# A change to a kernel

A Trainium2 kernel in raw Bass. Each change is traced through the code before it is run; then its result is given, and at the end why.

## The inputs

From the reference program:

~~~python
D_MODEL = 1024
BATCH = 1
SEQ = 512
DEPTH = 2
HEAD_DIM = 64
N_GROUPS = D_MODEL // HEAD_DIM
N_MEM_HEADS = 4
N_MIX_HEADS = N_GROUPS - N_MEM_HEADS
D_MIX = N_MIX_HEADS * HEAD_DIM
D_MEM = N_MEM_HEADS * HEAD_DIM
CHUNK = 128
Q_BLOCK = 128
N_MEM_TOKENS = 256
D_FF = 4 * D_MODEL
N_A_LAYERS = DEPTH - DEPTH // 2
N_B_LAYERS = DEPTH // 2
DN_ALPHA = (2 * DEPTH) ** 0.25
DN_BETA = (8 * DEPTH) ** -0.25
LN_EPS = 1e-5
kernel_name = "yoco_gmlp_fox_memory_hybrid"
_drawn_inputs = setup_inputs
def setup_inputs(seed: int = 0) -> dict:
    key = jax.random.key(seed)
    ks = jax.random.split(key, 20)
    f32 = jnp.float32
    d = D_MODEL
    nrm = lambda k, shp: jax.random.normal(k, shp, f32)
    x = nrm(ks[0], (BATCH, SEQ, d))
    mem = nrm(ks[1], (BATCH, N_MEM_TOKENS, d))
    a_w_in = nrm(ks[2], (N_A_LAYERS, d, 2 * D_MIX + D_MEM)) * d ** -0.5
    a_sgu_ln_g = 1.0 + 0.02 * nrm(ks[3], (N_A_LAYERS, D_MIX))
    a_sgu_ln_b = 0.02 * nrm(ks[4], (N_A_LAYERS, D_MIX))
    a_w_s = nrm(ks[5], (N_A_LAYERS, N_MIX_HEADS, CHUNK, CHUNK)) * (0.5 * CHUNK ** -0.5)
    a_b_s = 1.0 + 0.02 * nrm(ks[6], (N_A_LAYERS, N_MIX_HEADS, CHUNK))
    kv_wk = nrm(ks[7], (d, D_MIX)) * d ** -0.5
    kv_wv = nrm(ks[8], (d, D_MIX)) * d ** -0.5 * DN_BETA
    kv_wf = nrm(ks[9], (d, N_MIX_HEADS)) * d ** -0.5
    kv_w = jnp.concatenate([kv_wk, kv_wv, kv_wf], axis=-1)
    kv_b_f = jnp.linspace(1.0, 6.0, N_MIX_HEADS, dtype=f32) + 0.01 * nrm(ks[10], (N_MIX_HEADS,))
    b_w_q = nrm(ks[11], (N_B_LAYERS, d, D_MIX + D_MEM)) * d ** -0.5
    mk = nrm(ks[12], (DEPTH, d, D_MEM)) * d ** -0.5
    mv = nrm(ks[13], (DEPTH, d, D_MEM)) * d ** -0.5 * DN_BETA
    mem_w_kv = jnp.concatenate([mk, mv], axis=-1)
    w_o = nrm(ks[14], (DEPTH, D_MIX + D_MEM, d)) * (D_MIX + D_MEM) ** -0.5 * DN_BETA
    ln_g = 1.0 + 0.02 * nrm(ks[15], (DEPTH, 2, d))
    ln_b = 0.02 * nrm(ks[16], (DEPTH, 2, d))
    w_up = nrm(ks[17], (DEPTH, d, D_FF)) * d ** -0.5
    w_down = nrm(ks[18], (DEPTH, D_FF, d)) * D_FF ** -0.5 * DN_BETA
    return {"x": x, "mem": mem, "a_w_in": a_w_in, "a_sgu_ln_g": a_sgu_ln_g,
            "a_sgu_ln_b": a_sgu_ln_b, "a_w_s": a_w_s, "a_b_s": a_b_s,
            "kv_w": kv_w, "kv_b_f": kv_b_f, "b_w_q": b_w_q, "mem_w_kv": mem_w_kv,
            "w_o": w_o, "ln_g": ln_g, "ln_b": ln_b, "w_up": w_up, "w_down": w_down}
def setup_inputs(seed=0):
    import zlib
    import numpy as np
    out = dict(_drawn_inputs(seed))
    spreads = {}
    factors = {'mem': 4.469, 'a_sgu_ln_g': 28.711, 'a_sgu_ln_b': 29.714, 'a_b_s': 8.0, 'mem_w_kv': 3.627}
    for name, (base, spread) in spreads.items():
        noise = np.random.default_rng([zlib.crc32(name.encode()), seed]).standard_normal(out[name].shape)
        drawn = base * np.exp(spread * noise) if base else spread * noise
        out[name] = __import__('jax').numpy.asarray(drawn.astype(out[name].dtype))
    for name, factor in factors.items():
        out[name] = (out[name] * factor).astype(out[name].dtype)
    return out
~~~

## The kernel

This version passes the check below. Parts that the changes do not touch are left out, as marked.

~~~python
from contextlib import ExitStack
import concourse.bass as bass
from concourse import mybir
from concourse.alu_op_type import AluOpType as ALU
ACT = mybir.ActivationFunctionType
AX = mybir.AxisListType
F32 = mybir.dt.float32
F32R = mybir.dt.float32r
P = 128
HALF = P // 2
MASKED = -1.0e37
LN_EPS = 1e-5
class Pos:
    def __init__(self, base, trip=None, step=0):
        self.base, self.trip, self.step = base, trip, step
    def at(self, off=0, mul=1):
        n = self.base * mul + off
        return n if self.trip is None else self.trip * (self.step * mul) + n
    def half(self, off=0):
        n = (self.base + off) // 2
        return n if self.trip is None else self.trip * (self.step // 2) + n
    def plus(self, off):
        return Pos(self.base + off, self.trip, self.step)
    def times(self, mul, off=0):
        return Pos(self.base * mul + off, self.trip, self.step * mul)
    @property
    def slot(self):
        return self.base % 2
def wait(engine, semaphore, value):
    if not (isinstance(value, int) and value <= 0):
        engine.wait_ge(semaphore, value)
def trunk_kernel(nc, x, mem, a_w_in, a_sgu_ln_g, a_sgu_ln_b, a_w_s, a_b_s, kv_w, kv_b_f, b_w_q,
                 mem_w_kv, w_o, ln_g, ln_b, w_up, w_down, out):
    _, T, D = x.shape
    M = mem.shape[1]
    KT = D // P
    TT = T // P
    MT = M // P
    HEADS = a_w_s.shape[1]
    PAIRS = HEADS // 2
    DMIX = HEADS * HALF
    MEMPAIRS = (D - DMIX) // P
    FF = w_up.shape[2]
    FT = FF // P // 2
# ... lines 45 to 52 left out
    B_WO, G_WO = [18, 114], [18, 104]
# ... lines 54 to 57 left out
    B_BQ, G_BQ = 94, 84
    B_FOX, G_FOX = 96, 86
    WHOLE = [4, 6, 4]
    G_LN = [G_WO[0], G_DN[0][1], G_WO[1]]
    SPLIT_UNITS = [24, 25, 90, 91, 120, 121]
    AHEAD_UNITS = [28, 29, 94, None, 124, 125]
# ... lines 64 to 70 stand in the diff
    H_MEM, H_MV, H_WS = [0, 24], [4, 28], 5
    H_STEP = [8, 13]
    Q_MEM, Q_AQ, Q_BQ = [0, 4], 2, 6
    ctx = ExitStack()
    with ctx:
# ... lines 76 to 79 left out
        base = [(nc.sbuf_base + 63) // 64 * 64]
        def put(name, shape, dtype, offset=None):
            size = 4
            for n in shape[1:]:
                size *= n
            if offset is None:
                offset = base[0]
                base[0] += (size + 63) // 64 * 64
            assert offset + size <= nc.sbuf_usable_end, (name, offset + size)
            return nc.alloc_sbuf_tensor_at(name, shape, dtype, offset=offset)
        K1 = 1024
# ... lines 91 to 97 left out
        mk_twice = put("mk_twice", [P, 2 * MEMPAIRS, M], F32R)
        mk_rest = put("mk_rest", [P, 2 * MEMPAIRS, M], F32R)
        mv_hi = put("mv_hi", [P, MT, MEMPAIRS * P], F32R)
        mv_lo = put("mv_lo", [P, MT, MEMPAIRS * P], F32R)
        ident = put("ident", [P, P], F32)
# ... lines 103 to 105 left out
        causal = put("causal", [P, P], F32)
        causal_r = put("causal_r", [P, P], F32R)
        head_rows = put("head_rows", [P, PAIRS], F32)
# ... lines 109 to 117 stand in the diff
        sgu_rstd = put("sgu_rstd", [P, TT], F32)
        wf_raw = put("wf_raw", [P, KT, HEADS], F32)
        wf_hi = put("wf_hi", [P, KT, HEADS], F32R)
        wf_lo = put("wf_lo", [P, KT, HEADS], F32R)
        bf_row = put("bf_row", [P, HEADS], F32)
        v_tmp = put("v_tmp", [P, 2, T], F32)
        probs = put("probs", [P, 2, T], F32)
        top = base[0] + (128 - base[0]) % 512
        mix_hi = put("mix_hi", [P, KT, T], F32R, top)
        mix_lo = put("mix_lo", [P, KT, T], F32R, top + 16 * K1)
        qm = put("qm", [P, 2 * MEMPAIRS, T], F32R, top + 32 * K1)
# ... lines 129 to 131 left out
        pa_hi = put("pa_hi", [P, 2, MT, T], F32R, A0 + 24 * K1)
        pa_lo = put("pa_lo", [P, 2, MT, T], F32R, A0 + 32 * K1)
# ... lines 134 to 151 left out
        v_hi = put("v_hi", [P, 2, TT, P], F32R, A0 + 32 * K1)
        v_lo = put("v_lo", [P, 2, TT, P], F32R, A0 + 36 * K1)
        B0 = A0 + 40 * K1
        pb_hi = [put("pb_hi0", [P, TT + 1, T], F32R, B0), put("pb_hi1", [P, TT, TT + 1, P], F32R, B0)]
# ... lines 156 to 161 stand in the diff
        tri_r = put("tri_r", [P, T], F32R, B0 + 26 * K1)
        f_log = put("f_log", [P, TT, HEADS], F32, B0 + 28 * K1)
        f_abs = put("f_abs", [P, TT, HEADS], F32, B0 + 28 * K1 + 256)
# ... lines 165 to 204 left out
        sc = [psum("sc0"), psum("sc1")]
        tr = [psum("tr0"), psum("tr1")]
        pv = [psum("pv0"), psum("pv1")]
# ... lines 208 to 213 left out
        proj_free = [sem("proj_free0"), sem("proj_free1")]
        qk_hi = sem("qk_hi")
        fox_q_hi, fox_k_hi, k_copied = sem("fox_q_hi"), sem("fox_k_hi"), sem("k_copied")
        tr_done, tr_hi, tr_free = sem("tr_done"), sem("tr_hi"), sem("tr_free")
# ... lines 218 to 229 left out
        sc_done, max_done, exp_done = sem("sc_done"), sem("max_done"), sem("exp_done")
        inv_done, probs_ready = sem("inv_done"), sem("probs_ready")
        pv_done, mix_hi_ready, mix_ready = sem("pv_done"), sem("mix_hi_ready"), sem("mix_ready")
        vt_done, vt_hi, vt_ready = sem("vt_done"), sem("vt_hi"), sem("vt_ready")
# ... lines 234 to 236 left out
        f_done, f_out, lf_zeroed, f_step, f_act, cum_done = sem("f_done"), sem("f_out"), sem("lf_zeroed"), sem("f_step"), sem("f_act"), sem("cum_done")
# ... lines 238 to 270 left out
        def part_g(n, h, j):
            return Pos(G_LN[n] + WHOLE[n] + h * (KT - WHOLE[n]) + j - WHOLE[n])
# ... lines 273 to 280 left out
        def gated(j, c):
            return v_tmp[:, c, 0:2 * P] if j % 2 else gate_even[:, c]
        def tr_index(s, u):
            return s.times(8, T_STEP[s.base >= STEP_B] + u)
# ... lines 285 to 316 stand in the diff
        @block.sync
        def _(sp):
            def load(b, source):
                wait(sp, w_split, b.at(-1))
# ... lines 321 to 376 left out
        def _(pe):
            def products(target, terms, start=True, stop=True):
                for n, (lhs, rhs) in enumerate(terms):
                    last = pe.matmul(target, lhs, rhs, start=start and n == 0,
                                     stop=stop and n == len(terms) - 1)
                return last
# ... lines 383 to 385 left out
            def project(b, g, hi, lo, columns=T, order=range(KT), ready=None, parts=(0, KT),
                        start=True, stop=True):
                bank = proj[g.slot]
                for n in range(*parts):
                    k = order[n]
                    if n == 0:
                        pe.wait_ge(w_split, b.at(1))
                        if start:
                            wait(pe, proj_free[g.slot], g.half())
                    if ready:
                        ready(n)
                    last = products(bank[:, 0:columns], block_terms(b, k, hi[:, k], lo[:, k]),
                                    start and n == 0, stop and n == KT - 1)
                if parts[1] == KT:
                    last.then_inc(w_used, 1)
            def project_part(b, g, hi, lo, h, order=range(KT), parts=(0, KT), start=True, stop=True):
                own = tokens(h)
                for n in range(*parts):
                    k = order[n]
                    if n == 0:
                        pe.wait_ge(w_split, b.at(1))
                        if start:
                            wait(pe, proj_free[g.slot], g.half())
                    last = products(proj[g.slot][:, 0:HT], block_terms(b, k, hi[:, k, own], lo[:, k, own]),
                                    start and n == 0, stop and n == KT - 1)
                if parts[1] == KT and h:
                    last.then_inc(w_used, 1)
                elif parts[1] == KT and stop:
                    last.then_inc(part_done, 1)
# ... lines 415 to 426 left out
            def memory_projection(layer, c, parts=(0, KT)):
                def ready(k):
                    if k % 2 == 0:
                        pe.wait_ge(tr_free, T_MEM[layer] + k // 2 + 1)
                project(Pos(B_MEM[layer][c]), Pos(G_MEM[layer][c]), mem_hi[layer], mem_lo[layer], M, parts=parts,
                        ready=ready if c == 0 else None)
            def memory_values(layer):
                for c in range(2, 4):
                    g = Pos(G_MEM[layer][c])
                    pe.wait_ge(proj_free[g.slot], g.half(2))
                transposes(Pos(T_MV[layer]), [v_tmp[:, c, m * P:(m + 1) * P] for m in range(MT) for c in range(2)])
            def scores(s, u):
                head, i, n = u // TT, u % TT, keys(s, u) * P
                here = slice(i * P, (i + 1) * P)
                wait(pe, exp_done, s.at(u - 1, 8))
                bank = sc[u % 2]
                if fox(s):
                    c = step_kind(s).slot
                    if u == 0:
                        g = step_kind(s).times(3, G_FOX)
                        for q in (g, g.plus(1)):
                            pe.wait_ge(proj_free[q.slot], Pos(q.base, q.trip, q.step).half(2))
                        pe.wait_ge(row_ready, step_kind(s).at(1))
                        pe.wait_ge(q_copied, step_kind(s).at(2, 2))
                        pe.wait_ge(k_copied, step_kind(s).at(2, 2))
# ... lines 452 to 473 stand in the diff
                tiles = TT if fox(s) else MT
                for j in range(tiles):
                    seen = slice(j * P if fox(s) else 0, T)
                    if fox(s):
                        vh, vl = v_hi[:, c, j], v_lo[:, c, j]
                    else:
                        vh, vl = mv_hi[:, j, c * P:(c + 1) * P], mv_lo[:, j, c * P:(c + 1) * P]
                    ph, pl = seen_places(s, head, j)
                    last = products(pv[head][:, seen], [(vh, ph), (vh, pl), (vl, ph)], j == 0, j == tiles - 1)
                last.then_inc(pv_done, 1)
            def turn_values(s, j):
                g = j.times(3, G_FOX + 2)
                pe.wait_ge(proj_free[g.slot], g.half(2))
                if s is not None:
                    pe.wait_ge(mix_ready, s.at(1, 2))
# ... lines 489 to 522 stand in the diff
            def project_two(b, g, n, between=None):
                blocks = (b, g), (b.plus(1), g.plus(1))
                def high(c, k, h):
                    (u, q), own = blocks[c], tokens(h)
                    wh, wl = weights(u)
                    if k == 0 and h == 0:
                        pe.wait_ge(w_split, u.at(1))
                        wait(pe, proj_free[q.slot], q.half())
# ... lines 531 to 548 left out
                for k in range(KT + 2):
                    if k < KT:
                        high(0, k, 1)
                        high(1, k, 1)
                    if k >= 2:
                        low(0, k - 2, 1)
# ... lines 555 to 583 stand in the diff
                        memory_transposes(1, j - 2)
                layer_sums(n, 0, True)
                part(4, 1, (0, 3))
                layer_sums(n, 0, False)
                part(4, 1, (3, KT - 1))
# ... lines 589 to 592 left out
            def shift_sum(n):
                pe.wait_ge(shift_ready, n + 1)
                products(sc[0][:, :], [(ones_r[:, :], shift_in[:, :])]).then_inc(shift_done, 1)
            def layer_sums(n, h, early):
                g = part_g(n, h, KT - 1)
                for bank, adds, sums, done, count, last_tile in (
# ... lines 599 to 604 left out
                    part = (sums if early else last_tile)[:, tokens(h)]
# ... lines 606 to 622 left out
            def row_terms(k, t, n):
                hi, lo = down_parts(k)
                own, part = slice(t * P, (t + 1) * P), slice(n * T, (n + 1) * T)
# ... lines 626 to 630 left out
            def down_rows():
# ... lines 632 to 644 left out
                for t in range(TT):
                    late = [(n, k) for n in range(2) for k in range(FT - LATE, FT)]
# ... lines 647 to 653 left out
            def feed_forward(layer):
                for half in range(2):
# ... lines 656 to 693 left out
                    if half:
                        n = 2 * layer + 1
                        def part(j, h, c, parts=(0, KT)):
# ... lines 697 to 800 left out
            pair_step(Pos(STEP_B), Pos(B_FOX), Pos(G_FOX), values=Pos(0))
            with pe.Fori(0, 2) as i:
                for j in range(2):
# ... lines 804 to 812 stand in the diff
        @block.scalar
        def _(act):
            def prepare(b):
                if b.trip is None and b.base >= B_DN[1][1] + 2 * KT:
                    return
                act.wait_ge(w_landed[b.slot], b.half(2) * 16)
                wait(act, w_used, space(b))
                act.copy(weights(b)[0], w_raw[:, b.slot]).then_inc(w_hi_ready, 1)
            def prepare_row(k):
# ... lines 822 to 827 left out
                act.copy(down_parts(k)[0], w_raw[:, b.slot].rearrange("p k n -> p (k n)")).then_inc(w_hi_ready, 1)
            def turned_hi(t, target, source=None):
                act.wait_ge(tr_done, t.at(1))
                act.copy(target, tr[t.slot][:, :] if source is None else source).then_inc(tr_hi, 1)
# ... lines 832 to 839 left out
            def plain(b, g, target, function=ACT.Copy):
                act.wait_ge(w_used, b.at(1))
                act.activation(target, proj[g.slot][:, 0:target.shape[-1]], function).then_inc(proj_free[g.slot], 1)
# ... lines 843 to 845 left out
            def memory_projection(layer, c):
# ... lines 847 to 850 left out
                else:
                    plain(b, g, v_tmp[:, c - 2, 0:M])
            def memory_queries(b, g, c):
                halves(b, g, [qm[own_rows(head), 2 * c + head, :] for head in range(2)], scale=SCALE)
            def memory_values(layer):
                turned_hi(Pos(T_MV[layer]), mv_hi[:, :, :], tr[T_MV[layer] % 2][:, :].rearrange("p (m c) -> p m c", m=MT))
            def exponentials(s, u):
# ... lines 858 to 866 stand in the diff
                n, t = keys(s, u), tr_index(s, u)
                turned_hi(t, turned_places(s, u)[0],
                          tr[t.slot][:, 0:n * P].rearrange("p (j t) -> p j t", j=n))
# ... lines 870 to 875 stand in the diff
                if s.base < STEP_B:
                    plain(b, g, u_t[:, g.base - G_AU, :])
                else:
                    plain(b, g, v_tmp[:, g.slot, :])
            def fox_head(b, g, c, head):
                j, rows = (g.base - G_FOX) // 3 % 2, own_rows(head)
# ... lines 882 to 884 left out
            def pair_step(s, b=None, g=None, values=None, late=None):
                mixing = b is not None and s.base < STEP_B
                reading = b is not None and s.base >= STEP_B
                for u in range(8):
                    if mixing and u in (0, 3, 6):
                        prepare(b.plus(u // 3 + 1))
                    if reading and u in (0, 4, 7):
                        prepare(b.plus((u + 2) // 3 + (u == 0)))
                    if late is not None and u == 1:
                        prepare(late)
                    if ahead(s):
                        exponentials(s, u)
                    if u >= 2:
                        turned_probs(s, u - 2)
                    if not ahead(s):
                        exponentials(s, u)
                    if mixing and u in (2, 5):
                        step_projection(s, b.plus(u // 3), g.plus(u // 3), u // 3)
                    if reading and u == 2:
                        for head in range(2):
                            fox_head(b, g, 0, head)
                    if reading and u in (5, 6):
                        fox_head(b.plus(1), g.plus(1), 1, u - 5)
                attended(s, 0)
                turned_probs(s, 6)
                turned_probs(s, 7)
                if b is not None:
                    step_projection(s, b.plus(2), g.plus(2), 2)
                attended(s, 1)
                if values is not None:
                    act.wait_ge(vt_done, values.at(1))
                    act.copy(v_hi[:, values.slot], pv[0][:, :].rearrange("p (t c) -> p t c", t=TT)).then_inc(vt_hi, 1)
            def squares(n, j, g):
                if j.base < 2:
                    act.wait_ge(shifted, 2 * n + j.base + 1)
                else:
                    act.wait_ge(proj_free[g.slot], g.half(2))
                    wait(act, sq_added, j.at(ADD0[n] - 1))
                act.activation(square[:, j.slot, :], x32_tile(j), ACT.Square).then_inc(sq_ready, 1)
            def part_squares(n, j, h):
                g, own = part_g(n, h, j), tokens(h)
                act.wait_ge(proj_free[g.slot], g.half(2))
                act.wait_ge(sq_added, added(n, j - 2, h if j - 2 >= WHOLE[n] else None))
                act.activation(square[:, j % 2, own], x32[:, j, own], ACT.Square).then_inc(sq_ready, 1)
            def shift_source(n, g):
                act.wait_ge(proj_free[g % 2], g // 2 + 1)
                act.copy(shift_in[:, :], x32[:, 0]).then_inc(shift_ready, 1)
            def root(n, h):
                own = slice(2 * h, 2 * h + 2)
                act.wait_ge(ln_step, 5 * (2 * n + h) + 3)
                act.activation(ln_sqrt[:, own], ln_var[:, own], ACT.Sqrt, bias=eps[:, 0:1]).then_inc(ln_root, 1)
# ... lines 936 to 1124 left out
            act.copy(tri_r[:, :], tri_f[:, :]).then_inc(tri_set, 1)
            act.wait_ge(f_step, 2)
            act.activation(f_exp[:, :, :], f_abs[:, :, :], ACT.Exp).then_inc(f_act, 1)
            act.wait_ge(f_act, 1)
            act.activation(f_ln[:, :, :], f_exp[:, :, :], ACT.Ln, bias=1.0).then_inc(f_act, 1)
            act.wait_ge(f_step, 4)
# ... lines 1131 to 1134 left out
            pair_step(Pos(STEP_B), Pos(B_FOX), Pos(G_FOX), values=Pos(0))
            act.wait_ge(cum_done, 1)
            act.copy(cum[:, :], sc[0][:, :]).then_inc(f_act, 1)
            with act.Fori(0, 2) as i:
                for j in range(2):
# ... lines 1140 to 1147 stand in the diff
            prepare(Pos(B_UP[1][0] + 2))
            finish(2, 1, range(KT))
            prepare(Pos(B_UP[1][0] + 3))
            feed_forward(1)
            for t in range(TT):
                act.wait_ge(y_step, 2 * t + 1)
                act.activation(y_root[:, t:t + 1], y_mv[:, t, 1:2], ACT.Sqrt, bias=eps[:, 0:1]).then_inc(y_rooted, 1)
# ... lines 1155 to 1157 left out
        def _(dve):
            def rest(target, whole, hi):
                return dve.tensor_tensor(target, whole, hi.bitcast(F32), ALU.subtract)
            def prepare(b):
# ... lines 1162 to 1165 left out
                rest(lo, w_raw[:, b.slot], hi).then_inc(w_split, 1)
# ... lines 1167 to 1174 left out
            def halves(g, q, targets, his, scale=1.0):
# ... lines 1176 to 1183 left out
                last.then_inc(proj_free[g.slot], 1)
            def memory_lo(layer, n):
                pair = slice(2 * n, 2 * n + 2)
                turned_lo(Pos(T_MEM[layer] + n), Pos(H_MEM[layer] + n), mem_lo[layer][:, pair], mem_hi[layer][:, pair],
                          tr[(T_MEM[layer] + n) % 2][:, :].rearrange("p (k m) -> p k m", k=2))
            def memory_keys(layer, c):
                halves(Pos(G_MEM[layer][c]), Pos(Q_MEM[layer] + c),
                       [mk_rest[own_rows(head), 2 * c + head, :] for head in range(2)],
                       [mk_twice[own_rows(head), 2 * c + head, :] for head in range(2)])
            def memory_queries(g, q, c):
                halves(g, q, [qm[other_rows(head), 2 * c + head, :] for head in range(2)],
                       [qm[own_rows(head), 2 * c + head, :] for head in range(2)], SCALE)
            def memory_values(layer):
                turned_lo(Pos(T_MV[layer]), Pos(H_MV[layer]), mv_lo[:, :, :], mv_hi[:, :, :],
# ... lines 1198 to 1208 stand in the diff
            def turned_probs(s, u):
                n, t = keys(s, u), tr_index(s, u)
                hi, lo = turned_places(s, u)
                turned_lo(t, hi_index(s, u), lo, hi,
# ... lines 1213 to 1220 stand in the diff
                dve.wait_ge(tr_free, Pos(0, i, 2).at(T_AV + 2) if i is not None else T_AV + PAIRS)
                for n in range(TT):
                    if i is None:
                        dve.bn_stats(sgu_stats[:, n, PAIRS // 2 - 1], z_nat[:, n, DMIX - 2 * P:DMIX]).then_inc(bn_counted, 1)
# ... lines 1225 to 1227 left out
            def gate_stats(n):
                dve.wait_ge(bn_counted, TT * (PAIRS // 2))
                dve.bn_aggr(sgu_mv[:, n], sgu_stats[:, n]).then_inc(bn_step, 1)
            def gate_scale(n):
# ... lines 1232 to 1234 left out
                dve.scalar_tensor_tensor(out=z_nat[:, n], in0=z_nat[:, n], scalar=sgu_mv[:, n, 0:1], in1=g_all[:, :],
                                         op0=ALU.subtract, op1=ALU.mult).then_inc(zn_ready, 1)
            def gate_root():
                dve.wait_ge(bn_root, 1)
                dve.reciprocal(sgu_rstd[:, :], sgu_root[:, :]).then_inc(bn_step, 1)
            def gate_norm(n):
                dve.wait_ge(bn_step, TT + 1)
                dve.wait_ge(zn_ready, n + 1)
                dve.scalar_tensor_tensor(out=z_nat[:, n], in0=z_nat[:, n], scalar=sgu_rstd[:, n:n + 1], in1=b_all[:, :],
                                         op0=ALU.mult, op1=ALU.add).then_inc(zg_ready, 1)
            def fox_query(pair, g, head):
                j, rows = pair.slot, own_rows(head)
                dve.wait_ge(fox_q_hi, pair.at(head + 1, 2))
                last = dve.scalar_tensor_tensor(out=qs[other_rows(head), j, head, :], in0=proj[g.slot][rows, :], scalar=SCALE,
                                                in1=qs[rows, j, head, :].bitcast(F32), op0=ALU.mult, op1=ALU.subtract)
                if head:
                    last.then_inc(proj_free[g.slot], 1)
            def fox_key(pair, g, head):
                j, rows = pair.slot, own_rows(head)
                dve.wait_ge(fox_k_hi, pair.at(head + 1, 2))
                last = rest(kc[rows, j, head, :], proj[g.slot][rows, :], ks[rows, j, head, :])
                if head:
                    last.then_inc(proj_free[g.slot], 1)
            def cum_rows(pair):
                dve.wait_ge(f_step, 6)
                for head in range(2):
                    rows = other_rows(head)
# ... lines 1262 to 1271 stand in the diff
                        row_max(s, u)
                    if mixing and u in (0, 3, 6):
                        prepare(b.plus(u // 3 + 1))
                    if reading and u in (0, 4):
                        prepare(b.plus(u // 4 + 1))
# ... lines 1277 to 1283 stand in the diff
                        turned_probs(s, u - 2)
                    if not ahead(s):
                        normalize(s, u)
                    if s.base == STEP_A and 1 <= u <= TT:
                        gate_norm(u - 1)
                    if reading and u in (2, 3):
# ... lines 1290 to 1302 stand in the diff
                if fox(s) and values is not None:
                    cum_rows(values)
                attended(s, 1)
                if values is not None:
                    dve.wait_ge(vt_hi, values.at(1))
                    rest(v_lo[:, values.slot], pv[0][:, :].rearrange("p (t c) -> p t c", t=TT),
                         v_hi[:, values.slot]).then_inc(vt_ready, 1)
            def residual(n, b, g, j, first=True, target=None):
                tile = x32_tile(j)
                dve.wait_ge(w_used, b.at(1))
                dve.scalar_tensor_tensor(out=tile if target is None else target, in0=tile, scalar=ALPHA if first else 1.0, in1=proj[g.slot][:, :],
                                         op0=ALU.mult, op1=ALU.add).then_inc(proj_free[g.slot], 1)
            def shift_tiles(n, g):
                for j in range(2):
                    dve.wait_ge(proj_free[j], g // 2 + 1)
                    dve.tensor_tensor(x32[:, j], x32[:, j], shift[:, :], ALU.subtract).then_inc(shifted, 1)
            def shifted_residual(n, b, g, j, first=True):
                tile = x32_tile(j)
                if first:
                    dve.scalar_tensor_tensor(out=tile, in0=tile, scalar=ALPHA, in1=shift[:, :],
                                             op0=ALU.mult, op1=ALU.subtract).then_inc(pre_shifted, 1)
# ... lines 1324 to 1327 left out
                dve.tensor_tensor(tile, tile, proj[g.slot][:, :], ALU.add).then_inc(proj_free[g.slot], 1)
# ... lines 1329 to 1374 left out
            def feed_forward(layer):
                for half in range(2):
                    def up(tile):
# ... lines 1378 to 1382 left out
                        raw, here = h_raw[:, tile.slot:tile.slot + 1, :], bass.ds(tile.at(), 1)
# ... lines 1384 to 1556 left out
            dve.wait_ge(f_step, 1)
            dve.scalar_tensor_tensor(out=f_abs[:, :, :], in0=f_log[:, :, :], scalar=-1.0, in1=f_log[:, :, :],
                                     op0=ALU.mult, op1=ALU.min).then_inc(f_step, 1)
            dve.tensor_scalar(f_neg[:, :, :], f_log[:, :, :], -1.0, 0.0, ALU.mult, ALU.max).then_inc(f_step, 1)
            dve.wait_ge(f_step, 3)
            dve.wait_ge(f_act, 2)
            dve.tensor_tensor(f_sp[:, :, :], f_ln[:, :, :], f_neg[:, :, :], ALU.add).then_inc(f_step, 1)
            dve.wait_ge(f_step, 4)
# ... lines 1565 to 1568 left out
            last.then_inc(f_step, 1)
            pair_step(Pos(STEP_B), Pos(B_FOX), Pos(G_FOX), values=Pos(0))
            dve.wait_ge(f_act, 4)
            for r in (32, 96):
                last = rest(cum[r:r + 32, :], sc[0][r:r + 32, :], cum[r:r + 32, :])
            last.then_inc(f_step, 1)
            cum_rows(Pos(0))
            with dve.Fori(0, 2) as i:
                for j in range(2):
# ... lines 1578 to 1585 stand in the diff
            feed_forward(1)
            dve.wait_ge(out_landed, 32)
            for t in range(TT):
                halves_of = [slice(c * T, (c + 1) * T) for c in range(2)]
# ... lines 1590 to 1595 left out
                for c, part in enumerate(halves_of):
                    dve.scalar_tensor_tensor(out=y_nat[:, t, part], in0=rows_of[t][c][:, :], scalar=y_mv[:, t, 0:1],
                                             in1=g_out[:, part], op0=ALU.subtract, op1=ALU.mult).then_inc(y_centred, 1)
                dve.wait_ge(y_rooted, t + 1)
                dve.reciprocal(y_rstd[:, t:t + 1], y_root[:, t:t + 1]).then_inc(y_step, 1)
                dve.wait_ge(y_step, 2 * t + 2)
                for c, part in enumerate(halves_of):
                    dve.wait_ge(y_centred, 2 * t + c + 1)
                    dve.scalar_tensor_tensor(out=y_nat[:, t, part], in0=y_nat[:, t, part], scalar=y_rstd[:, t:t + 1],
                                             in1=b_out[:, part], op0=ALU.mult, op1=ALU.add).then_inc(y_done, 1)
# ... lines 1606 to 1725 left out
~~~

## The check

Each version is built for the chip and then run in the instruction-level simulator with its race detector on. The run must end, and the outputs must be finite and agree with the reference within bounds. A version can fail by a data race, a semaphore race, a deadlock, NaN or inf, wrong values, a read of memory that it has not written, or a refusal by the build. The simulator fills memory that was never written with NaN and refuses most reads of bytes that still belong to an earlier tile.

## Change 1, to the kernel above

~~~diff
--- before.py
+++ after.py
@@ -64,7 +64,7 @@
     EARLY_UNITS = [26, 27, 28, 29, 30, 31, 92, 93, 94, 122, 123, 124, 125]
     PART0, SQ0, ADD0 = [0, 4, 6], [0, 12, 22], [0, 9, 16]
     HT = T // 2
-    STEP_A, STEP_B, STEP_FOX, STEP_LAST = 0, 2, 3, 9
+    STEP_A, STEP_B, STEP_FOX, STEP_LAST = 0, 2, 3, 8
     T_MEM, T_X, T_MV, T_AV, T_PAR, T_WS = [0, 39], 4, [12, 43], 13, 19, 20
     T_STEP = [23, 28]
     LATE = 4
@@ -109,9 +109,9 @@
         eps = put("eps", [P, 1], F32)
         par_raw = put("par_raw", [64, P], F32)
         par = put("par", [P, 64], F32)
-        neg_max = put("neg_max", [P, 8], F32)
-        row_sum = put("row_sum", [P, 8], F32)
-        inv_sum = put("inv_sum", [P, 8], F32)
+        neg_max = put("neg_max", [P, 16], F32)
+        row_sum = put("row_sum", [P, 16], F32)
+        inv_sum = put("inv_sum", [P, 16], F32)
         sgu_stats = put("sgu_stats", [P, TT, PAIRS // 2, 6], F32)
         sgu_mv = put("sgu_mv", [P, TT, 2], F32)
         sgu_root = put("sgu_root", [P, TT], F32)
@@ -156,6 +156,8 @@
         pb_lo = [put("pb_lo0", [P, TT + 1, T], F32R, B0 + 10 * K1), put("pb_lo1", [P, TT, TT + 1, P], F32R, B0 + 10 * K1)]
         pm_hi = put("pm_hi", [P, 2, MT, T], F32R, B0)
         pm_lo = put("pm_lo", [P, 2, MT, T], F32R, B0 + 10 * K1)
+        pn_hi = put("pn_hi", [P, 2, MT, T], F32R, top)
+        pn_lo = put("pn_lo", [P, 2, MT, T], F32R, top + 16 * K1)
         cum = put("cum", [P, T], F32R, B0 + 20 * K1)
         lf_hi = put("lf_hi", [P, TT, P], F32R, B0 + 22 * K1)
         lf_lo = put("lf_lo", [P, TT, P], F32R, B0 + 24 * K1)
@@ -285,32 +287,36 @@
         def hi_index(s, u):
             return s.times(8, H_STEP[s.base >= STEP_B] + u)
         def fox(s):
-            return STEP_FOX <= s.base < STEP_LAST
+            return STEP_FOX <= s.base <= STEP_LAST
+        def double(s):
+            return s.trip is None and s.base == STEP_B
         def step_kind(s):
-            return s.plus(-STEP_FOX) if fox(s) else Pos({0: 0, 1: 1, STEP_B: 0, STEP_LAST: 1}[s.base])
+            return s.plus(-STEP_FOX) if fox(s) else s
         def ahead(s):
-            return s.trip is None and s.base in (STEP_LAST - 1, STEP_LAST)
+            return s.trip is None and s.base == STEP_LAST
         def step_tile(s):
             return step_kind(s).at() if fox(s) else PAIRS + step_kind(s).at()
         def keys(s, u):
-            return u % TT + 1 if fox(s) else MT
+            return u % TT + 1 if fox(s) else 2 * MT if double(s) else MT
         def own_rows(head):
             return slice(head * HALF, (head + 1) * HALF)
         def other_rows(head):
             return own_rows(1 - head)
+        def double_places(pair):
+            return (pn_hi, pn_lo) if pair else (pm_hi, pm_lo)
         def turned_places(s, u):
             head, i, n = u // TT, u % TT, keys(s, u)
             here = slice(i * P, (i + 1) * P)
+            if double(s):
+                return [part[:, :, :, here].rearrange("p h j t -> p (h j) t") for part in double_places(head)]
             if not fox(s):
-                pair = (pm_hi, pm_lo) if s.base >= STEP_B else (pa_hi, pa_lo)
-                return [part[:, head, 0:n, here] for part in pair]
+                return [part[:, head, 0:n, here] for part in (pa_hi, pa_lo)]
             if head == 0:
                 return [part[0][:, 0:n, here] for part in (pb_hi, pb_lo)]
             return [part[1][:, TT - n:TT, n, :] for part in (pb_hi, pb_lo)]
         def seen_places(s, head, j):
             if not fox(s):
-                pair = (pm_hi, pm_lo) if s.base >= STEP_B else (pa_hi, pa_lo)
-                return [part[:, head, j, :] for part in pair]
+                return [part[:, head, j, :] for part in (pa_hi, pa_lo)]
             if head == 0:
                 return [part[0][:, j, j * P:T] for part in (pb_hi, pb_lo)]
             return [part[1][:, TT - 1 - j, j + 1:, :].rearrange("p b t -> p (b t)") for part in (pb_hi, pb_lo)]
@@ -452,22 +458,43 @@
                     products(bank[:, 0:n], [(qc[:, c, head, here], kc[:, c, head, 0:n])], stop=False)
                     products(bank[:, here], [(ident_r[:, :], causal_r[:, :])], start=False, stop=False)
                     last = products(bank[:, 0:n], [(qs[:, c, head, here], ks[:, c, head, 0:n])], start=False)
+                elif double(s):
+                    if u == 0:
+                        for q in range(MEMPAIRS):
+                            pe.wait_ge(proj_free[q], (G_BQ + q) // 2 + 1)
+                    for own in (2 * head, 2 * head + 1):
+                        last = products(bank[:, own % 2 * M:(own % 2 + 1) * M],
+                                        [(qm[:, own, here], mk_rest[:, own, :]), (qm[:, own, here], mk_twice[:, own, :])])
                 else:
                     own = step_kind(s).at(head, 2)
-                    if u == 0 and s.base in (STEP_A, STEP_B):
+                    if u == 0 and s.base == STEP_A:
                         for q in range(MEMPAIRS):
-                            pe.wait_ge(proj_free[q], ((G_AQ, G_BQ)[s.base == STEP_B] + q) // 2 + 1)
+                            pe.wait_ge(proj_free[q], (G_AQ + q) // 2 + 1)
                     last = products(bank[:, 0:n], [(qm[:, own, here], mk_rest[:, own, :]), (qm[:, own, here], mk_twice[:, own, :])])
                 last.then_inc(sc_done, 1)
             def turn(s, u):
                 pe.wait_ge(probs_ready, s.at(u + 1, 8))
                 tiles = [probs[:, u % 2, j * P:(j + 1) * P] for j in range(keys(s, u))]
                 transposes(tr_index(s, u), tiles[::-1] if fox(s) and u >= TT else tiles)
+            def attend_pair(s, pair):
+                pe.wait_ge(tr_free, tr_index(s, pair * TT + TT - 1).at(1))
+                wait(pe, mix_ready, s.at(pair - 1, 2))
+                ph, pl = double_places(pair)
+                own = slice(pair * P, (pair + 1) * P)
+                for head in range(2):
+                    if pair == 0 and head == 1:
+                        pe.wait_ge(f_step, 1)
+                    for j in range(MT):
+                        vh, vl = mv_hi[:, j, own], mv_lo[:, j, own]
+                        last = products(pv[head][:, :], [(vh, ph[:, head, j, :]), (vh, pl[:, head, j, :]), (vl, ph[:, head, j, :])],
+                                        j == 0, j == MT - 1)
+                last.then_inc(pv_done, 1)
             def attend(s, head):
+                if double(s):
+                    attend_pair(s, head)
+                    return
                 pe.wait_ge(tr_free, tr_index(s, head * TT + TT - 1).at(1))
                 wait(pe, mix_ready, s.at(head - 1, 2))
-                if s.base == STEP_B and head == 1:
-                    pe.wait_ge(f_step, 1)
                 c = step_kind(s).slot
                 if fox(s) and head == 0:
                     pe.wait_ge(vt_ready, step_kind(s).at(1))
@@ -489,34 +516,31 @@
                 for t in range(TT):
                     last = pe.transpose(pv[0][:, t * P:(t + 1) * P], v_tmp[:, g.slot, t * P:(t + 1) * P], ident[:, :])
                 last.then_inc(vt_done, 1)
-            def pair_step(s, b=None, g=None, values=None, extra=None, early=0, after=None):
+            def pair_step(s, b=None, g=None, values=None, extra=None):
                 at = [0, 5, 7] if s.base in (STEP_A, STEP_B) else [0, 3, 6]
                 at += [8, 11, 14, 16, 18, 19, 21, 24]
                 def filler(n):
                     if b is not None:
                         c = at[n] // KT
                         project(b.plus(c), g.plus(c), x_hi, x_lo, parts=(at[n] - c * KT, at[n + 1] - c * KT))
-                    elif extra and n in extra:
-                        out_start(1, *extra[n])
+                    elif extra:
+                        for part in extra.get(n, ()):
+                            out_start(1, *part)
                 for u in range(8):
                     filler(u)
-                    if u >= early and ahead(s):
+                    if ahead(s):
                         scores(s, u)
                     if u >= 2:
                         turn(s, u - 2)
                     if not ahead(s):
                         scores(s, u)
                 attend(s, 0)
-                if after:
-                    scores(after, 0)
                 turn(s, 6)
                 filler(8)
                 turn(s, 7)
                 if s.base == STEP_B:
                     cumulate()
                 filler(9)
-                if after:
-                    scores(after, 1)
                 attend(s, 1)
                 if values is not None:
                     turn_values(s, values)
@@ -555,29 +579,29 @@
                         if k >= 3:
                             low(1, k - 3, 1)
                 low(1, KT - 1, 1)
-            out_order = [[6, 7, 0, 1, 2, 3, 4, 5], [6, 0, 1, 2, 3, 4, 5, 7]]
+            out_order = [6, 7, 0, 1, 2, 3, 4, 5]
             def out_start(layer, c, n):
                 def ready(n):
                     if layer:
-                        pe.wait_ge(mix_ready, 2 * (STEP_B + n) + 2)
+                        pe.wait_ge(mix_ready, 2 * STEP_B + n + 1 if n < 2 else 2 * (STEP_FOX + n - 2) + 2)
                     elif n < 2:
                         pe.wait_ge(mix_ready, 2 * n + 2)
                     else:
                         pe.wait_ge(sgu_ready, 2 * (n - 1))
-                project(Pos(B_WO[layer] + c), Pos(G_WO[layer] + c), mix_hi, mix_lo, order=out_order[layer],
+                project(Pos(B_WO[layer] + c), Pos(G_WO[layer] + c), mix_hi, mix_lo, order=out_order,
                         ready=ready, parts=(n, n + 1))
             def out_projection(layer):
                 b, g, n = Pos(B_WO[layer]), Pos(G_WO[layer]), 2 * layer
-                project(b.plus(2), g.plus(2), mix_hi, mix_lo, order=out_order[layer], parts=(0, 5))
+                project(b.plus(2), g.plus(2), mix_hi, mix_lo, order=out_order, parts=(0, 5))
                 shift_sum(n)
-                project(b.plus(2), g.plus(2), mix_hi, mix_lo, order=out_order[layer], parts=(5, KT))
+                project(b.plus(2), g.plus(2), mix_hi, mix_lo, order=out_order, parts=(5, KT))
                 if layer == 0:
                     memory_transposes(1, 0)
-                project(b.plus(3), g.plus(3), mix_hi, mix_lo, order=out_order[layer])
+                project(b.plus(3), g.plus(3), mix_hi, mix_lo, order=out_order)
                 if layer == 0:
                     memory_transposes(1, 1)
                 def part(j, h, parts=(0, KT)):
-                    project_part(b.plus(j), part_g(n, h, j), mix_hi, mix_lo, h, out_order[layer], parts)
+                    project_part(b.plus(j), part_g(n, h, j), mix_hi, mix_lo, h, out_order, parts)
                 for j in range(4, KT):
                     part(j, 0)
                     if layer == 0 and j < 6:
@@ -804,9 +828,9 @@
                     pair_step(Pos(STEP_FOX + j, i, 2), Pos(B_FOX + 3 * (j + 1), i, 6),
                               Pos(G_FOX + 3 * (j + 1), i, 6), values=Pos(j + 1, i, 2))
             pair_step(Pos(7), Pos(B_FOX + 15), Pos(G_FOX + 15), values=Pos(5))
-            pair_step(Pos(8), extra={0: (0, 0), 1: (0, 1), 3: (1, 0), 5: (0, 2), 9: (1, 1)}, after=Pos(STEP_LAST))
-            pair_step(Pos(STEP_LAST), extra={0: (1, 2), 2: (0, 3), 4: (1, 3), 6: (0, 4), 8: (0, 5)}, early=2)
-            for c, n in ((0, 6), (1, 4), (0, 7), (1, 5), (1, 6), (1, 7)):
+            pair_step(Pos(STEP_LAST), extra={0: [(0, 0)], 1: [(0, 1)], 2: [(0, 2)], 3: [(0, 3)], 4: [(1, 0)], 5: [(0, 4)], 6: [(1, 1)],
+                                             7: [(1, 2)], 8: [(0, 5), (1, 3)], 9: [(0, 6), (1, 4)]})
+            for c, n in ((1, 5), (1, 6), (0, 7), (1, 7)):
                 out_start(1, c, n)
             out_projection(1)
             feed_forward(1)
@@ -858,9 +882,14 @@
                 n = keys(s, u) * P
                 if ahead(s) and u >= 2:
                     act.wait_ge(tr_done, tr_index(s, u - 2).at(1))
-                elif s.base == STEP_LAST:
-                    act.wait_ge(tr_done, tr_index(Pos(s.base - 1), u + 6).at(1))
                 act.wait_ge(max_done, s.at(u + 1, 8))
+                if double(s):
+                    for head in range(2):
+                        own, column = slice(head * M, (head + 1) * M), slice(2 * u + head, 2 * u + head + 1)
+                        last = act.activation(probs[:, u % 2, own], sc[u % 2][:, own], ACT.Exp, bias=neg_max[:, column],
+                                              accum_out=row_sum[:, column])
+                    last.then_inc(exp_done, 1)
+                    return
                 act.activation(probs[:, u % 2, 0:n], sc[u % 2][:, 0:n], ACT.Exp, bias=neg_max[:, u:u + 1],
                                accum_out=row_sum[:, u:u + 1]).then_inc(exp_done, 1)
             def turned_probs(s, u):
@@ -870,6 +899,11 @@
             def attended(s, head):
                 rows = slice(head * HALF, (head + 1) * HALF)
                 act.wait_ge(pv_done, s.at(head + 1, 2))
+                if double(s):
+                    for part in range(2):
+                        last = act.copy(mix_hi[own_rows(part), PAIRS + head, :], pv[part][own_rows(part), :])
+                    last.then_inc(mix_hi_ready, 1)
+                    return
                 act.copy(mix_hi[rows, bass.ds(step_tile(s), 1), :], pv[head][rows, :].rearrange("p (a t) -> p a t", a=1))\
                     .then_inc(mix_hi_ready, 1)
             def step_projection(s, b, g, c):
@@ -1140,8 +1174,7 @@
                     pair_step(Pos(STEP_FOX + j, i, 2), Pos(B_FOX + 3 * (j + 1), i, 6),
                               Pos(G_FOX + 3 * (j + 1), i, 6), values=Pos(j + 1, i, 2))
             pair_step(Pos(7), Pos(B_FOX + 15), Pos(G_FOX + 15), values=Pos(5))
-            pair_step(Pos(8), late=Pos(B_WO[1] + 1))
-            pair_step(Pos(STEP_LAST))
+            pair_step(Pos(STEP_LAST), late=Pos(B_WO[1] + 1))
             out_projection(1)
             act.dma_start(g_out[:, :], ln_g[1, 1:2, :].broadcast_to([P, D])).then_inc(out_landed, 16)
             act.dma_start(b_out[:, :], ln_b[1, 1:2, :].broadcast_to([P, D])).then_inc(out_landed, 16)
@@ -1198,11 +1231,23 @@
                           tr[T_MV[layer] % 2][:, :].rearrange("p (m c) -> p m c", m=MT))
             def row_max(s, u):
                 dve.wait_ge(sc_done, s.at(u + 1, 8))
+                if double(s):
+                    dve.tensor_reduce(neg_max[:, 2 * u:2 * u + 2], sc[u % 2][:, :].rearrange("p (h m) -> p h m", h=2), AX.X, ALU.max,
+                                      negate=True).then_inc(max_done, 1)
+                    return
                 dve.tensor_reduce(neg_max[:, u:u + 1], sc[u % 2][:, 0:keys(s, u) * P], AX.X, ALU.max,
                                   negate=True).then_inc(max_done, 1)
             def normalize(s, u):
                 own = probs[:, u % 2, 0:keys(s, u) * P]
                 dve.wait_ge(exp_done, s.at(u + 1, 8))
+                if double(s):
+                    dve.reciprocal(inv_sum[:, 2 * u:2 * u + 2], row_sum[:, 2 * u:2 * u + 2]).then_inc(inv_done, 1)
+                    dve.wait_ge(inv_done, s.at(u + 1, 8))
+                    for head in range(2):
+                        part = probs[:, u % 2, head * M:(head + 1) * M]
+                        last = dve.tensor_scalar(part, part, inv_sum[:, 2 * u + head:2 * u + head + 1], None, ALU.mult)
+                    last.then_inc(probs_ready, 1)
+                    return
                 dve.reciprocal(inv_sum[:, u:u + 1], row_sum[:, u:u + 1]).then_inc(inv_done, 1)
                 dve.wait_ge(inv_done, s.at(u + 1, 8))
                 dve.tensor_scalar(own, own, inv_sum[:, u:u + 1], None, ALU.mult).then_inc(probs_ready, 1)
@@ -1213,8 +1258,13 @@
                           tr[t.slot][:, 0:n * P].rearrange("p (j t) -> p j t", j=n))
             def attended(s, head):
                 rows = slice(head * HALF, (head + 1) * HALF)
+                dve.wait_ge(mix_hi_ready, s.at(head + 1, 2))
+                if double(s):
+                    for part in range(2):
+                        last = rest(mix_lo[own_rows(part), PAIRS + head, :], pv[part][own_rows(part), :], mix_hi[own_rows(part), PAIRS + head, :])
+                    last.then_inc(mix_ready, 1)
+                    return
                 tile = bass.ds(step_tile(s), 1)
-                dve.wait_ge(mix_hi_ready, s.at(head + 1, 2))
                 rest(mix_lo[rows, tile, :], pv[head][rows, :].rearrange("p (a t) -> p a t", a=1),
                      mix_hi[rows, tile, :]).then_inc(mix_ready, 1)
             def gate_count(i):
@@ -1262,10 +1312,10 @@
                     last = dve.tensor_scalar(kc[rows, pair.slot, head, :], cum[rows, :].bitcast(F32),
                                              head_rows[rows, bass.ds(pair.at(), 1)], None, ALU.mult)
                 last.then_inc(row_ready, 1)
-            def pair_step(s, b=None, g=None, values=None, late=None, after=None, early=0):
+            def pair_step(s, b=None, g=None, values=None, late=None):
                 mixing = b is not None and s.base < STEP_B
                 reading = b is not None and s.base >= STEP_B
-                if ahead(s) and not early:
+                if ahead(s):
                     row_max(s, 0)
                 for u in range(8):
                     if not ahead(s):
@@ -1277,7 +1327,7 @@
                     if late is not None and u == 1:
                         prepare(late)
                     if ahead(s):
-                        if early <= u + 1 < 8:
+                        if u + 1 < 8:
                             row_max(s, u + 1)
                         normalize(s, u)
                     if u >= 2:
@@ -1290,13 +1340,9 @@
                         fox_query(values, g, u - 2)
                     if reading and u == 6:
                         fox_key(values, g.plus(1), 0)
-                if after is not None:
-                    row_max(after, 0)
                 turned_probs(s, 6)
                 attended(s, 0)
                 turned_probs(s, 7)
-                if after is not None:
-                    row_max(after, 1)
                 if reading:
                     prepare(b.plus(3))
                     fox_key(values, g.plus(1), 1)
@@ -1578,8 +1624,7 @@
                     pair_step(Pos(STEP_FOX + j, i, 2), Pos(B_FOX + 3 * (j + 1), i, 6), Pos(G_FOX + 3 * (j + 1), i, 6),
                               values=Pos(j + 1, i, 2))
             pair_step(Pos(7), Pos(B_FOX + 15), Pos(G_FOX + 15), values=Pos(5))
-            pair_step(Pos(8), late=Pos(B_WO[1] + 1), after=Pos(STEP_LAST))
-            pair_step(Pos(STEP_LAST), early=2)
+            pair_step(Pos(STEP_LAST), late=Pos(B_WO[1] + 1))
             out_projection(1)
             finish(2, 1, {2: (lambda: prepare(Pos(B_UP[1][0] + 2)),)})
             prepare(Pos(B_UP[1][0] + 3))
~~~

### Trace

1. The hunks, in order.
 - `STEP_LAST` goes from 9 to 8.
 - `neg_max`, `row_sum`, `inv_sum` widen from 8 to 16 columns.
 - New `pn_hi` at `top` and `pn_lo` at `top + 16 * K1`, each [P,2,MT,T] F32R. These are the addresses of `mix_hi` and `mix_lo`.
 - `fox` now covers 3..8; `double(s)` is base 2; `step_kind`, `ahead`, `keys` and the place helpers follow.
 - PE: double `scores`, `attend_pair`, `pair_step` without `after`/`early`, one `out_order`, new `ready` thresholds, new `extra` lists.
 - ACT: double exponentials and attended, one wait removed. DVE: double row_max, normalize and attended.
 - The final step's calls lose one step on all three engines.

2. Shapes. D=1024, T=512, KT=8, TT=4, M=256, MT=2, HEADS=12, PAIRS=6, MEMPAIRS=2. `mix_hi` is [P,8,512] fp32, 16 KiB per partition, 2 KiB per tile. `pn_hi` is 2·2·512·4 = 8 KiB, so it covers mix tiles 0..3. `pn_lo` covers tiles 0..3 of `mix_lo` likewise. `pm_hi` is 8 KiB at B0, `pm_lo` at B0+10K, ending at B0+18K, below `cum` at B0+20K.

3. Step numbering. Before: steps 0,1 in layer A, 2 memory, 3..8 fox, 9 memory. After: 0,1, 2 double, 3..8 fox. Counters per step (8 scores, 2 pv_done, 2 mix_ready) are kept: the double branches increment `sc_done`, `max_done`, `exp_done`, `inv_done`, `probs_ready` once per u, and `pv_done`, `mix_hi_ready`, `mix_ready` once per pair. `s.at(u+1, 8)` therefore stays consistent for step 3. A later wait for a count past step 8's would need step 9; none is printed. `tr_index` base 28+8s: with step 9 gone, the last index is 28+64+7=99, formerly 107. Does a later transpose use an index above that? Part of the file is left out, so this cannot be tied down.

4. Double scores. Bank `sc[u%2]` is one 2 KiB bank of 512 fp32. For u=0, own 0 writes columns 0:256 and own 1 columns 256:512. Each `products` starts with start=True and the second with start=False, stop. Does the second group's start clear the first group's bits? The Trainium skill's PSUM page says it clears the written bits of the whole bank, not data; the first group is complete by then, so its data stands. For u=4..7, head=1, own 2 and 3. `qm` and `mk` have four slots, indexed 2·pair+head in `memory_keys`/`memory_queries`, so own/2 is the pair. Correct.
 The wait on `proj_free[q]` >= (84+6... ) uses `G_BQ`=84: q=0 gives 43, q=1 gives (85)//2+1=43, the same as the old branch.

5. `row_max` reads the bank as [p, 2, 256], reduces X, giving two columns 2u:2u+2, max index 15 below 16. `exponentials` uses column 2u+head; bias neg_max, `accum_out` to row_sum 2u+head. The increment sits on the second of two in-order ACT instructions. ACT is strict FIFO, and PE's wait on `exp_done` also needs the first complete. Does the checker order an earlier same-engine instruction? The kept code relies on the same form: in `cum_rows` and `halves` only `last` increments after several writes.
 `normalize`: reciprocal of [P,2], wait inv_done, then two tensor_scalars over disjoint halves. Closed.

6. `turn` for double: keys 4, four tiles of probs [P,512], so four transposes into `tr` slot. Tile order j=0,1 head 0, j=2,3 head 1. `turned_places` returns `part[:, :, :, here].rearrange("p h j t -> p (h j) t")`: strides h = 2·512, j = 512, mergeable to 4 entries of stride 512. tr source [p, 4, t] matches. Formerly MT tiles; the full bank of 512 columns is used by fox with n=4 too.

7. Overlap of pn with mix. pair 1's probabilities go to `pn` for u=4..7 of step 2. Who else touches mix tiles 0..3 then? Readers: the layer 0 output projection, long finished before step 2, since its LN, feed-forward and layer 1 queries follow through `proj_free` and data dependency. Other tenants at `top` could exist in omitted lines 134 to 151 (`A0` unprinted): h tiles, mem_hi, x_hi and so on. `qm` sits at top+32K, beyond. Does a tenant of `top` such as feed-forward data live in step 2? Before the change mix tiles were first written in layer 1 at step 2's attended: old `step_tile` for step 2 gave PAIRS+0=6, and fox step 3 wrote tile 0. Step 2 to step 3 is a narrow interval, and tiles 6 of both mix buffers were already writable in step 2. `prepare` places are separate. Tiles 0..3 being free in step 2 rests on unprinted allocations.

8. Writers after pn: step 3's attended(0) copies into `mix_hi` tile 0, and this overlaps pn_hi head 0, j=0. PE must have finished `attend_pair(s,1)`. ACT at step 3 waits `pv_done` 7; step 2 pair 1's increment is 6, and PE completes in order. DVE writes `mix_lo` after `mix_hi_ready`. Closed by `act.wait_ge(pv_done, s.at(head + 1, 2))`. Likewise pair 1's own attended writes tiles 6+1=7, at 14 KiB, beyond 8 KiB. Pair 0's attended writes tile 6. No overlap with pn.
 DVE pn_lo in u=4..7 versus `mix_lo`: the chain `tr_free` to PE, `pv_done` to ACT and `mix_hi_ready` to DVE orders the two DVE writes.

9. pm against `pb`: both at B0. Step 3's turned_probs(0) writes pb_hi0 while attend_pair(s,0) read pm. turn of step 3 comes after the PE attends of step 2; ACT's turned write waits `tr_done` from a PE transpose issued after. Closed. Does pm collide with layer 1 setup, e.g. `f_log` at B0+28K? No.

10. pv banks. Double pair 0 uses both pv[0] and pv[1]; the f_log projection formerly used pv[1], since the wait `f_step >= 1` guarded head 1. The new code keeps it at pair 0, head 1, before pv[1]. Could this deadlock? In DVE order `dve.wait_ge(f_step, 1)` precedes `pair_step(STEP_B)`, so f_step 1 precedes it. Pair 1 waits `mix_ready` >= s.at(0,2)=4+0... `s.at(pair-1,2)` = 4 for pair 0 and 5−... base*2+pair−1: pair 0 gives 3, pair 1 gives 4.

11. That needs care. With old scheme, head h waited 2s+h−1 because it reuses pv[h], last drained one step earlier: head 0 of step s last read by event 2(s−1)+1 = 2s−1; value 2s−1. Head 1 of step s: previous use is event 2s, value 2s. For double, pair 1 writes both pv banks that pair 0 drained; pair 0's event is number 2s+1 = 5. The wait is for 4. Is anything else ordering it? Between attends: turn(6), cumulate, turn(7). Pair 1 also waits `tr_free` for index tr_index(7), incremented by DVE `turned_lo` of u=7.

12. DVE order in `pair_step`: `turned_probs(s, 6)`, `attended(s, 0)`, `turned_probs(s, 7)`. So the u=7 `tr_free` comes after DVE's attended(0), which read both pv banks, and that waited `mix_hi_ready` 5, after ACT's copies. The wait `pe.wait_ge(tr_free, tr_index(s, pair * TT + TT - 1).at(1))` with pair=1 covers u=7. DVE is in order, so its read is retired before. Pair 0's wait of 3 must cover both banks: step 1's head 1 event is 4. Pair 0 head 1 writes pv[1]; waits f_step 1, and layers of work lie between, with `f_done` written to pv[1] afterwards. pv[0] event is 3. Closed.

13. Step 3 head 0 then: pv[0] last read by event 6, its wait is 2·3−1=5. But `turn_values(Pos(STEP_B), Pos(0))` waits `mix_ready >= s.at(1,2)` = 5 before transposing into pv[0]. Event 5 is pair 0; event 6 is pair 1, which reads pv[0] (ACT copy to tile 7 rows 0:64, and DVE rest). Old: event 5 was head 0, the pv[0] drain. Now `attend_pair(s,1)` writes pv[0], and `turn_values` follows `attend(s, 1)` immediately on PE, overwriting `pv[0]` with only `proj_free[g.slot]` and `mix_ready >= 5` as waits, unless the `s is not None` path has more in the one unprinted line 488.

14. Does `proj_free` order it? g = j.times(3, G_FOX+2) = 88, slot 0, g.half(2)=45: the second increment for the value group. ACT `step_projection(s, b.plus(2), ...)` copies v_tmp before `attended(s, 1)` in ACT order. The other increment is from `w_used`/ACT plain. plain increments only once per group; half(2) for 88 is 45, for completion of group 88. So it is met before ACT's attended(1). The diff shows lines "pe.wait_ge(mix_ready, s.at(1, 2))" followed directly, after one hidden boundary, by `for t in range(TT)` at the next hunk's top. The context there is contiguous with line 489, and the hunk heading shows 489 is `for t`, so nothing is missing.

15. Run it: attend_pair(1) ends, `pv_done` reaches 6; ACT begins its copy of pv[0] rows 0:64. PE meanwhile has mix_ready=5 already (needed through tr_free, step 12) and transposes v_tmp into pv[0]. ACT's and DVE's read of pv[0] is unordered with PE's write: same bank and quadrants 0 and 1. In old code head 1 used pv[1] only, so 5 sufficed.

16. Remaining places, briefly. `out_start` thresholds: n=0 needs tile 6, event 5 = 2·2+1; n=1 tile 7, event 6; n=2 tile 0, event 8 = 2·3+2. Correct. n=7 is tile 5, event 18, asked only after the last step. In `extra`, n=6 is tile 4, step 7. `ahead` at step 8: scores(u) precede turn(u−2), with DVE taking row_max(u+1) before normalize(u); ACT waits `tr_done` of u−2. Consistent.

17. The firm fault is the PE write to pv[0] in `turn_values` at step 2 against the ACT and DVE drains of pair 1. No printed wait orders them, on any schedule, and the race detector should report it. Wrong values would be the consequence, but the race is met first.

Verdict before the run: it fails with a data race (chance of passing: 6 in 100).

### Result

The version failed with a data race.

~~~text
PsumBankConflict: PSUM bank conflict (core 0): Activation READ(pv0) and the earlier PE WRITE(pv0) both use PSUM bank 6, partitions 0-31, and nothing orders them: the earlier instruction is PE instruction #3123 and engine Activation is only synchronized with PE instructions through #3119.
Prior Instruction I-3436 :  PE Matmult out=[dt.float32@pv0_set+384:[[512, 128], [1, 128]]] in=[dt.float32@ident_59_set:[[128, 128], [1, 128]], dt.float32@v_tmp_80_set+384:[[1024, 128], [1, 128]]] start_tensor_calc=True stop_tensor_calc=True is_transpose=True tile_size=(128, 128) tile_position=(0, 0)  update:S[vt_done]++1
Current Instruction I-6615 : ACT TensorCopy wait:S[pv_done]>=6 out=[dt.float32r@mix_hi_82_set+3584:[[4096, 64], [1, 512]]] in=[dt.float32@pv0_set:[[512, 64], [1, 512]]] 
~~~

## Trying a fix

Steps 13 to 15 found this. PE #3123 is the last transpose of `turn_values` into `pv0`. The conflicting Activation instruction, waiting `pv_done` >= 6, is pair 1's copy into `mix_hi` tile 7 (3584 = 7·512). The repair makes PE wait for `mix_ready` 6 after step 2; fox steps keep their wait.

~~~diff
--- before.py
+++ after.py
@@ -513,5 +513,5 @@
                 pe.wait_ge(proj_free[g.slot], g.half(2))
                 if s is not None:
-                    pe.wait_ge(mix_ready, s.at(1, 2))
+                    pe.wait_ge(mix_ready, s.at(2 if double(s) else 1, 2))
                 for t in range(TT):
                     last = pe.transpose(pv[0][:, t * P:(t + 1) * P], v_tmp[:, g.slot, t * P:(t + 1) * P], ident[:, :])
~~~

For step 2 the wait becomes 6. DVE raises it after its own drain of both banks, which follows ACT's copies through `mix_hi_ready`, so both readers precede the transposes. No deadlock is expected: ACT and DVE reach `attended(s, 1)` before they wait for `vt_done` and `vt_hi`. The remaining risk is a fault the race hid: a tenant of `top` beside `pn_hi`, or a left-out count that still expects step 9. Passing is more likely than not. Chance of passing: 77 in 100.

The patched version passed the check.

The run confirms that asking for 6 at step 2 orders the drains before the transposes, and that no hidden fault stopped the simulator; the patched version was not run on a chip. The patch cures the fault and keeps the joined memory step. It also holds the transposes until the `pv[1]` subtraction, after which `mix_ready` is raised, although they write only `pv[0]`.

## Why change 1 failed

By the Trainium skill's PSUM page, two engines on one bank and quadrant must be ordered. Before the change, step 2's head 1 wrote only `pv[1]`, so waiting for head 0's drain freed `pv[0]`. By that page an overlap on a chip raises `PSUM_COLLISION` and returns wrong data, so a chip could go wrong here too; it was not run there.

The trace in hindsight. The forecast was right. Steps 13 to 15 decided it, with the right bank, engines and event numbers.

Step 13 is false in "the one unprinted line 488": that line is printed and is the `mix_ready` wait itself, as step 14 then finds. Step 14 is false in "the second increment for the value group": each group increments `proj_free` once, so there is no "other increment" either, and 45 is (88+2)//2, the 45th increment of `proj_free[0]`, the one for group 88. Step 14 also credits the diff of change 1 with the `mix_ready` line, which that diff does not print; the kernel listing does. Step 10 first gives `s.at(pair-1,2)` as 4 for pair 0, which is false; its closing values, 3 and 4, are right. Step 11 puts `cumulate` between `turn(6)` and `turn(7)`; the code calls it after `turn(7)`.

Step 7 left the tenants of `top` open. Step 12 relied on left-out lines for the later writer of `pv[1]` and for where `tr_free` is incremented. Step 3 left transposes past index 99 open. The patched version keeps those parts, and the check raises nothing there.

To carry over. When a change makes a later round refill a bank, recheck every later writer of that bank: a wait on an earlier round's drain count no longer covers it, and some wait must order the writer after the last drain.
